# A change to a kernel

A Trainium2 kernel in raw Bass. Each change is traced through the code before it is run; then its result is given, and at the end why.

## The inputs

From the reference program:

~~~python
D_MODEL = 1024
BATCH = 1
SEQ = 512
DEPTH = 2
GRID_W = 64
CTX_LEN = 256
N_MIXERS = 2
N_ATT = (DEPTH + 1) // 2
N_RWKV = DEPTH // 2
HEAD_DIM = 64
ATT_Q_HEADS = D_MODEL // HEAD_DIM
ATT_KV_HEADS = ATT_Q_HEADS // 4
ATT_GROUP = ATT_Q_HEADS // ATT_KV_HEADS
WINDOW = 128
BLOCK = 128
ROPE_BASE = 10000.0
RWKV_HEADS = D_MODEL // HEAD_DIM
DECAY_LORA = 64
ICLR_LORA = 64
GATE_LORA = 128
D_FF = 4 * D_MODEL
NORM_EPS = 1e-6
GN_EPS = 64e-5
NEG_INF = -1e30
F32 = jnp.float32
PLE_DIM = 256
N_EVEN = (DEPTH + 1) // 2
N_ODD = DEPTH // 2
DA_HEADS = 4
DA_HEAD_DIM = 64
DA_V_DIM = 2 * DA_HEAD_DIM
DA_QK_WIDTH = DA_HEADS * 2 * DA_HEAD_DIM
DA_WIDTH = DA_HEADS * DA_V_DIM
HG_HEADS = 4
HG_KDIM = 128
HG_VDIM = 128
HG_KWIDTH = HG_HEADS * HG_KDIM
HG_WIDTH = HG_HEADS * HG_VDIM
HG_CHUNK = 64
DL_HEADS = 16
DL_HEAD_DIM = D_MODEL // DL_HEADS
DL_PAIRS = ((128, 1), (512, 4), (2048, 16))
FFN_DIM = 4 * D_MODEL
ROPE_THETA = 500000.0
ROT_DIM = 64 // 4
ALPHA = (2 * DEPTH) ** 0.25
def setup_inputs(seed=0):
    out = dict(first_inputs(seed))
    for name, value in second_inputs(seed + 1).items():
        if name != "x":
            out[name + "_2"] = value
    return out
def setup_inputs(seed=0):
    import zlib
    import numpy as np
    out = dict(_drawn_inputs(seed))
    spreads = {}
    factors = {'ada_b': 2.792,
     'att_q_gain': 8.0,
     'att_k_gain': 8.0,
     'att_sink': 8.0,
     'rwkv_w1': 5.484,
     'rwkv_w2': 5.829,
     'rwkv_gn_g': 3.213,
     'rwkv_gn_b': 46.947,
     'da_lambda_2': 5.601,
     'da_subln_g_2': 64.0,
     'hg_lb_logits_2': 26.859,
     'hg_norm_g_2': 64.0,
     'ple_norm_g_2': 4.297,
     'ln1_g_2': 4.101,
     'ln1_b_2': 4.279,
     'ln2_g_2': 4.182,
     'ln2_b_2': 4.528}
    for name, (base, spread) in spreads.items():
        noise = np.random.default_rng([zlib.crc32(name.encode()), seed]).standard_normal(out[name].shape)
        drawn = base * np.exp(spread * noise) if base else spread * noise
        out[name] = jnp.asarray(drawn.astype(out[name].dtype))
    for name, factor in factors.items():
        out[name] = (out[name] * factor).astype(out[name].dtype)
    return out
~~~

## The kernel

This version passes the check below. Parts that the changes do not touch are left out, as marked.

~~~python
# ... lines 1 to 4 stand in the diff
P = 128
F32 = mybir.dt.float32
F32R = mybir.dt.float32r
ALU = mybir.AluOpType
ACT = mybir.ActivationFunctionType
AX = mybir.AxisListType
MUL, ADD, SUB, MAX, MIN = ALU.mult, ALU.add, ALU.subtract, ALU.max, ALU.min
T = 512
TC = 256
TT = T + TC
CH = 64
RING = 3
# ... lines 17 to 22 left out
def _vec_layout():
    at = 0
    for name, n in [("adab0", 48), ("adab1", 48), ("n10", 8), ("n11", 8), ("n20", 8), ("n21", 8),
                    ("qg", 1), ("kg", 1), ("sink", 16), ("mu", 48), ("w0", 16), ("a0", 8), ("kk", 8),
                    ("ka", 8), ("rk", 8), ("gng", 8), ("gnb", 8), ("c", 16),
                    ("ln1g0", 8), ("ln1b0", 8), ("ln2g0", 8), ("ln2b0", 8), ("plg0", 8),
                    ("ln1g1", 8), ("ln1b1", 8), ("ln2g1", 8), ("ln2b1", 8), ("plg1", 8),
                    ("subg", 1), ("hgg", 1), ("lb", 8), ("lam", 4), ("e6", 1), ("e5", 1), ("egn", 1),
# ... lines 31 to 34 left out
NVEC = _vec_layout()
class Sig:
# ... lines 37 to 39 left out
    def up(self, *key, by=1):
        self.n += by
        assert not self.final or self.value[key] == self.n, (self.name, key)
        self.value[key] = self.n
        return self.sem, by
    def at(self, *key):
        assert not self.final or key in self.value, (self.name, key)
        return self.sem, self.value.get(key, 1)
    def all(self):
        return self.sem, max(self.value.values(), default=1)
# ... lines 50 to 93 left out
PANELS = _panels()
PIDX = {key: n for n, (key, _, _) in enumerate(PANELS)}
# ... lines 96 to 98 left out
    for p, (_, stage, kc) in enumerate(PANELS):
# ... lines 100 to 110 left out
UNITS, PUNITS, FIRST = _units()
def program(nc, ins, out_d, scratch):
    ctx = ExitStack()
    uid = [0]
    def alloc(stack, shape, dt=F32, name="t"):
        uid[0] += 1
        return stack.enter_context(nc.sbuf_tensor(f"{name}{uid[0]}", shape, dt))
    sigs = []
    def sig(name):
        sigs.append(Sig(ctx, nc, name))
        return sigs[-1]
# ... lines 122 to 124 left out
    B = [ctx.enter_context(nc.psum_tensor(f"ps{i}", [P, 512], F32)) for i in range(8)]
    CST = alloc(ctx, [P, 5, P], name="cst")
# ... lines 127 to 130 left out
    ADA = alloc(ctx, [P, 2, 6, 8, 2], name="ada")
# ... lines 132 to 135 left out
    ID, ONES, BONES = CST[:, 0, :], CST[:, 1, :], CST[:, 2, :]
# ... lines 137 to 141 left out
    def vec(name, i=0, n=1, rows=slice(0, P)):
        a = VCOLS[name][0] + i
        return VEC[rows, a:a + n]
    MAIN, CTX = (0, T, 0), (T, TC, 1)
    BOTH = [MAIN, CTX]
    w_in = [sig(f"panel_in{i}") for i in range(RING)]
# ... lines 148 to 150 left out
    def sp_panels(e, upto):
        while sent[0] <= upto:
            p = sent[0]
            if p >= RING:
                if PANELS[p - RING][2] == 0:
                    e.wait_ge(*raw_at(p - RING))
                else:
                    e.wait_ge(*w_lo.at(PUNITS[p - RING][-1]))
            e.dma_start(RW[p % RING][:, :], ins["w"][p]).then_inc(*w_in[p % RING].up(p, by=16))
            sent[0] += 1
# ... lines 161 to 167 left out
    def act_hi(e, u):
        p, kc, m, _, held, _ = UNITS[u]
        w = RW[p % RING][:, :].rearrange("p (k n) -> p k n", k=kc)[:, :, m * P:m * P + P]
        if m == 0:
            e.wait_ge(*w_in[p % RING].at(p))
        if held is not None:
            e.wait_ge(*unit_done[PANELS[UNITS[held][0]][1]].at("unit", held))
        e.activation(unit(u)[0][:, 0:kc, :], w, ACT.Copy).then_inc(*w_hi.up(u))
    def dve_lo(e, u):
        p, kc, m, _, _, _ = UNITS[u]
        w = RW[p % RING][:, :].rearrange("p (k n) -> p k n", k=kc)[:, :, m * P:m * P + P]
        hi, lo = unit(u)
        e.wait_ge(*w_hi.at(u))
        e.tensor_tensor(lo[:, 0:kc, :], w, hi[:, 0:kc, :].bitcast(F32), SUB).then_inc(*w_lo.up(u))
    def pe_tile(e, u, out, x):
        kc = UNITS[u][1]
        hi, lo = unit(u)
# ... lines 185 to 194 left out
    SG = alloc(stS, [P, 2, T], name="sg")
# ... lines 196 to 208 left out
    def start_act(e):
# ... lines 210 to 218 left out
        e.activation(SC[:, :, :], vec("c", 0, 16).rearrange("p (k c) -> p k c", c=2), ACT.Exp,
                     scale=-1.0).then_inc(*sc_ac.up("exp"))
# ... lines 221 to 276 left out
    class Norm:
# ... lines 278 to 313 left out
        def rate(self, e, s):
            r = self.sums(s)
            e.wait_ge(*self.mm.at(s))
            e.activation(r, B[self.banks[s]][:, 0:self.segs[s][1]], ACT.Ln, scale=1.0 / 1024,
                         bias=vec("e6")).then_inc(*self.ac.up("ln", s))
            e.wait_ge(*self.ac.at("ln", s))
            e.activation(r, r, ACT.Exp, scale=-0.5).then_inc(*self.ac.up("r", s))
        def act_step(self, e, i):
            if i < len(self.steps):
# ... lines 323 to 325 left out
                e.activation(q, q, ACT.Identity, scale=MOD[:, self.layer, self.which, k, c:c + 1],
                             bias=ADA[:, self.layer, 3 * self.which, k, c:c + 1]).then_inc(*self.ac.up("mod", s, k))
# ... lines 328 to 361 left out
    SQ, QR = n0.Q[0:2], n0.Q[2:4]
# ... lines 363 to 382 left out
        o, n, _ = BOTH[s]
# ... lines 384 to 386 left out
    def hsrc(hi, lo, sg):
        return lambda k: (hi[:, k, sg[0]:sg[0] + sg[1]], lo[:, k, sg[0]:sg[0] + sg[1]])
# ... lines 389 to 432 left out
    def qkv_pe(e):
        def norm(t):
# ... lines 435 to 478 left out
    def qkv_act(e):
        def norm(t):
# ... lines 481 to 488 left out
        for t, (m, s) in enumerate(QTILES):
            n = BOTH[s][1]
            q, sq = QR[t % 2][:, 0:n], SQ[t % 2][:, 0:n]
# ... lines 492 to 531 left out
    def qkv_dve(e):
# ... lines 533 to 541 left out
        def rope(t):
            if QTILES[t][1] == 1:
                return
            q, sq, d = QR[t % 2][:, :], SQ[t % 2][:, :], qk_dst(t)
# ... lines 546 to 639 left out
    def att_act(e):
        def scores(n):
            for j, (i, i0, b0, cnt) in enumerate(ATILES[n]):
# ... lines 643 to 648 left out
                e.activation(S4[n % 3][:, i, i0 * P:(i0 + cnt) * P], B[t % 4][:, 0:cnt * P], ACT.Copy,
                             scale=0.125).then_inc(*at_ac.up("score", t))
# ... lines 651 to 763 left out
        def __init__(self, u0, mm, ac, dv, src, segs, add, tail, then, ready=None):
# ... lines 765 to 811 left out
    def gated(layer, part):
        def add(e, m, sg, b):
            d = res(m, sg)
            return e.scalar_tensor_tensor(out=d, in0=b, scalar=ADA[:, layer, part, m, sg[2]:sg[2] + 1], in1=d,
                                          op0=MUL, op1=ADD)
        return add
# ... lines 818 to 825 left out
        def __init__(self, stage, src, segs, st, HH, HL, gate, alpha, tick, norm, tail=None, then=(), bank_read=None):
# ... lines 827 to 917 left out
                    e.tensor_tensor(r, r, r, MUL).then_inc(*self.dv.up("sq", f))
# ... lines 919 to 951 left out
    n1.hi, n1.lo = HH0, HL0
# ... lines 953 to 979 left out
    FE, BON, YS = scratch["fe"], scratch["bon"], scratch["ys"]
# ... lines 981 to 994 left out
    NB = alloc(stF, [P, 24], name="nb")
# ... lines 996 to 1010 left out
    MIXES = [(1, BOTH, 1, 0), (4, BOTH, 1, 1), (5, [MAIN], 2, 2), (0, [MAIN], 8, 4), (2, BOTH, 8, 12), (3, BOTH, 8, 20)]
# ... lines 1012 to 1014 left out
        o, n, _ = sg
# ... lines 1016 to 1024 left out
    def alone(e, s):
        if s.n:
            e.wait_ge(*s.now())
    def feat_pe(e):
        after(e, mlp0.dv)
        for s, sg in enumerate(BOTH):
# ... lines 1031 to 1034 left out
        def tile(g, i, s):
            t = FT_ORDER.index((g, i, s))
            mu, segs, nu, u0 = MIXES[g]
# ... lines 1038 to 1041 left out
            hi, lo = unit(u)
# ... lines 1043 to 1082 left out
        def bonus(m):
# ... lines 1084 to 1107 left out
    def feat_act(e):
        after(e, mlp0.mm, mlp0.dv, ad_dv)
        for s, sg in enumerate(BOTH):
# ... lines 1111 to 1118 left out
        for s, sg in enumerate(BOTH):
            o, n, c = sg
            for k in range(8):
                e.wait_ge(*fn_dv.at("mul", s, k))
                e.activation(H[:, k, o:o + n], H[:, k, o:o + n], ACT.Identity, scale=MOD[:, 1, 0, k, c:c + 1],
                             bias=ADA[:, 1, 0, k, c:c + 1]).then_inc(*fn_ac.up("h", s, k))
# ... lines 1125 to 1128 left out
        def mix(g):
            mu, segs, nu, u0 = MIXES[g]
# ... lines 1131 to 1163 left out
        for i in range(8):
# ... lines 1165 to 1167 left out
            for q in range(4 * i, 4 * i + 4):
# ... lines 1169 to 1173 left out
                e.activation(TM[j][:, 0:n], B[4 + q % 2][:, 0:n], ACT.Sigmoid,
                             bias=NB[:, 8 * d + m:8 * d + m + 1]).then_inc(*ft_ac.up("dec", q))
# ... lines 1176 to 1254 left out
    def feat_dve(e):
        after(e, mlp0.mm)
        for s, sg in enumerate(BOTH):
# ... lines 1258 to 1261 left out
        for s, sg in enumerate(BOTH):
# ... lines 1263 to 1275 left out
        def mix(g):
            mu, segs, nu, u0 = MIXES[g]
# ... lines 1278 to 1339 left out
        for t in range(18):
            if 0 < t < 17:
                kfloor(t - 1)
            if t < 16:
# ... lines 1344 to 1348 left out
                e.tensor_scalar(TM[j + 1][:, 0:n], TM[j][:, 0:n], vec("kk", m), None, MUL).then_inc(*ft_dv.up("kk", t))
# ... lines 1350 to 1356 left out
        for t in range(16):
# ... lines 1358 to 1360 left out
            else:
                e.wait_ge(*ft_ac.at("evac", 5, m, s))
                e.wait_ge(*ft_ac.at("bonus", m))
# ... lines 1364 to 1371 left out
    def feat_sp(e):
        e.wait_ge(*fn_dv.at("mul", 0, 7))
        e.dma_start(XSAVE, X[:, :, :]).then_inc(*x_out.up("x", by=16))
        sp_panels(e, PIDX["r", 0])
        for i in range(8):
            sp_panels(e, min(PIDX["r", 0] + (i + 4) // 2, PIDX["kr", 0] + 1))
            e.wait_ge(*ft_ac.at("evac", 3, i, 0))
            e.dma_start(fe_dst(1, i, MAIN), BS[:, i, :].rearrange("p (c t) -> p c t", t=CH)).then_inc(*r_out.up(i, by=16))
# ... lines 1380 to 1385 left out
            for s, (o, n, _) in enumerate(BOTH):
                e.wait_ge(*ft_ac.at("at", i, s))
                e.dma_start(ATS[i, :, o:o + n], TM[8 + s][:, 0:n]).then_inc(*at_out[s].up(i, by=16))
        def rates(t):
# ... lines 1390 to 1392 left out
            if t > 2:
                e.wait_ge(*ft_dv.at("gate", t - 3))
# ... lines 1395 to 1400 left out
        for t in range(16):
            m, s = KV[t]
            n, j = BOTH[s][1], 4 * (t % 3)
            sp_panels(e, PIDX["kr", 0] + (m + 5) // 2)
# ... lines 1405 to 1407 left out
                    "p (c t) -> p c t", t=CH)).then_inc(*tm_out[j + x].up("k", t, by=16))
            if t < 13:
                rates(t + 3)
        for t in range(16):
            m, s = KV[t]
            n = BOTH[s][1]
            sp_panels(e, PIDX["vr", 0] + min(3, (m + 5) // 2))
            e.wait_ge(*ft_ac.at("evac", 5, m, s))
            e.dma_start(fe_dst(6, m, BOTH[s]), TM[t % 12][:, 0:n].rearrange(
                "p (c t) -> p c t", t=CH)).then_inc(*tm_out[t % 12].up("v", t, by=16))
            if s == 0:
                e.wait_ge(*ft_dv.at("bon", m))
# ... lines 1420 to 1437 stand in the diff
    x_room = [X[:, 2 * j:2 * j + 2, :].rearrange("p a (h n) -> p (a h) n", n=CH) for j in range(4)]
    UV = [[x_room[0], x_room[1]], [x_room[2], x_room[3]]]
    BT = [[alloc(stW, [P, 16, CH], name="bt") for _ in range(2)] for _ in range(2)]
    XA = [alloc(stW, [P, 8, CH], name="xa") for _ in range(2)]
    XT = [[alloc(stW, [P, 8, CH], name="xt") for _ in range(2)] for _ in range(2)]
    QQ = [alloc(stW, [P, 8, CH], name="qq") for _ in range(2)]
    ZZ = [alloc(stW, [P, 8, CH], name="zz") for _ in range(2)]
    SS = [alloc(stW, [P, 8, CH], name="ss") for _ in range(2)]
    YY = [alloc(stW, [P, 8, CH], name="yy") for _ in range(2)]
    IN16 = alloc(stW, [P, 16, 16], name="in16")
    RI = alloc(stW, [P, 16, 16], name="ri")
    RT = alloc(stW, [P, 16, 16], name="rt")
    TP = alloc(stW, [P, 16, 16], name="tp")
    ZERO = GX[2][:, :, :].rearrange("p h n -> p (h n)")[:, 0:1040]
    stW.close()
    sn_mm, sn_ac, sn_dv = [[sig(f"scan_{x}{d}") for d in range(2)] for x in ("mm", "act", "dve")]
    sn_po = sig("scan_pool")
# ... lines 1455 to 1460 stand in the diff
    NCH = 12
# ... lines 1462 to 1467 stand in the diff
            if new:
                yield from (("g", d, i + 2, 4) for d in range(2))
            if i >= 0:
                yield from (("z", d, i, 1) for d in range(2))
                yield from (("u", d, i, 1) for d in range(2))
                if i < NCH - 1:
                    yield from (("s", d, i, 1) for d in range(2))
                if is_main(i):
                    yield from (("y", d, i, 1) for d in range(2))
            if new:
                yield from (("bt", d, i + 2, 2) for d in range(2))
            for d in range(2):
# ... lines 1480 to 1489 left out
    SPLACE = {tile: n for n, tile in enumerate(STILES)}
    def sbank(*tile):
        return B[SPLACE[tile] % 8]
    def sbank_free(e, *tile):
        if SPLACE[tile] >= 8:
            seg, d, i, k = STILES[SPLACE[tile] - 8]
            if seg in ("bt", "v", "z", "y", "u"):
                e.wait_ge(*sn_ac[d].at(seg, i, k))
            if seg not in ("bt", "v", "z", "y"):
                e.wait_ge(*sn_dv[d].at(seg, i, k))
    def half(par):
        return slice(64 * par, 64 * par + 64)
    fl = lambda b: b[:, :].rearrange("p (a t) -> p a t", t=CH)
# ... lines 1503 to 1508 left out
    def scan_pe(e):
        scan_start(e)
        for seg, d, i, _ in SEGS:
            mm, ac, dv = sn_mm[d], sn_ac[d], sn_dv[d]
            ar, bk, G, uv, bt, xa, xt, qq = (AR[d][i % 3], BK[d], GG[d][i % 3], UV[d][i % 2], BT[d][i % 2], XA[d],
# ... lines 1514 to 1516 left out
            if seg == "g":
                n2 = 2 if is_main(i) else 1
                e.wait_ge(*dv.at("tilde", i))
# ... lines 1520 to 1576 left out
            elif seg == "z":
# ... lines 1578 to 1582 left out
                e.wait_ge(*(dv.at("state", i - 1) if i else sn_set.at("s", d)))
# ... lines 1584 to 1602 left out
            else:
# ... lines 1604 to 1606 left out
                if i == NCH - 1:
# ... lines 1608 to 1612 left out
    def chunk_done(e, d, i):
        e.wait_ge(*sn_mm[d].at("y" if is_main(i) else "s", i))
    def scan_act(e):
# ... lines 1616 to 1621 left out
        def gates(d, i):
            e.wait_ge(*sn_dv[d].at("f", i))
            if i > 0:
                e.wait_ge(*sn_dv[d].at("tilde", i - 1))
            e.activation(EP[d][:, :, :], EM[d][:, :, :], ACT.Exp, scale=-DECAY).then_inc(*sn_ac[d].up("ep", i))
            e.activation(EM[d][:, :, :], EM[d][:, :, :], ACT.Exp, scale=DECAY).then_inc(*sn_ac[d].up("em", i))
        def b2(d, i):
            e.wait_ge(*sn_dv[d].at("b", i))
            if i > 0:
                e.wait_ge(*sn_mm[d].at("bt", i - 1))
            e.activation(BK[d][:, :, 2, :], BK[d][:, :, 0, :], ACT.Copy).then_inc(*sn_ac[d].up("b2", i))
        def load(d, i):
            c, first = CHUNKS[d][i], 1 if CHUNKS[d][i] < 8 else 2
            if i > 0:
                e.wait_ge(*sn_dv[d].at("tilde", i - 1))
            if i > 1:
                e.wait_ge(*sn_mm[d].at("v", i - 2, 1))
            e.dma_start(LD[d][:, 4 * d, :, :], FE[c, :, 5 * d, :, :]).then_inc(*sn_d[d].up(i, by=16))
            e.dma_start(LD[d][:, first - d:5 - d, :, :], FE[c, :, first:5, :, :]).then_inc(*sn_ld[d].up(i, by=16))
            e.dma_start(VV[d][i % 2][:, :, :], FE[c, :, 6, :, :]).then_inc(*sn_v[d][i % 2].up(i, by=16))
        def z(d, i):
            e.wait_ge(*sn_mm[d].at("z", i))
            if i > 0:
                e.wait_ge(*sn_mm[d].at("u", i - 1))
            e.activation(ZZ[d][:, :, :], fl(sbank("z", d, i, 0)), ACT.Copy).then_inc(*sn_ac[d].up("z", i, 0))
        def u(d, i):
            e.wait_ge(*sn_mm[d].at("u", i))
            e.activation(UV[d][i % 2][half(0), 0:16:2, :], fl(sbank("u", d, i, 0))[half(0), :, :], ACT.Copy).then_inc(
# ... lines 1650 to 1655 stand in the diff
        def bt(d, i):
            e.wait_ge(*sn_mm[d].at("bt", i))
            for par in range(2):
                e.activation(BT[d][i % 2][:, par:16:2, :], fl(sbank("bt", d, i, par)), ACT.Copy).then_inc(
                    *sn_ac[d].up("bt", i, par))
        def v(d, i):
            for hf in range(2):
                src = sbank("v", d, i, hf)[0:64, :].rearrange("p (j a c) -> p j a c", j=4, a=2)
                e.wait_ge(*sn_mm[d].at("v", i, hf))
                e.activation(UV[d][i % 2][0:64, 8 * hf + 1:8 * hf + 8:2, :], src[:, :, 1, :], ACT.Copy).then_inc(
                    *sn_ac[d].up("vo", i, hf))
                e.activation(UV[d][i % 2][64:128, 8 * hf:8 * hf + 8:2, :], src[:, :, 0, :], ACT.Copy).then_inc(
                    *sn_ac[d].up("v", i, hf))
        for i in range(-3, NCH):
            new, next_ = 0 <= i + 2 < NCH, i + 3 < NCH
# ... lines 1671 to 1682 left out
            for d in range(2):
                if is_main(i):
# ... lines 1685 to 1688 left out
            if next_:
                b2(0, i + 3)
            if new:
                if i > 0:
                    chunk_done(e, 0, i)
                    chunk_done(e, 1, i)
                v(0, i + 2)
                v(1, i + 2)
            if next_:
                b2(1, i + 3)
    def scan_dve(e):
        scan_start(e)
# ... lines 1701 to 1706 stand in the diff
            F = EM[d]
            e.wait_ge(*sn_d[d].at(i))
            if i > 0:
                e.wait_ge(*sn_dv[d].at("tilde", i - 1))
            e.tensor_scalar(F[:, :, 0:1], D[:, :, MID:MID + 1], -1.0, None, MUL).then_inc(*sn_dv[d].up("f0", i))
            e.tensor_tensor(F[:, :, 1:CH + 1], D, D[:, :, MID:MID + 1].broadcast_to([P, 8, CH]), SUB).then_inc(
                *sn_dv[d].up("f", i))
        def tilde(d, i, part):
            L = [LD[d][:, j, :, :] for j in range(5)]
            r, k, kk, b = L[1:5] if d == 0 else L[0:4]
            ar, bk, fx = AR[d][i % 3], BK[d], FX[d][i % 3]
            past, now = slice(0, CH), slice(1, CH + 1)
            up, down = EP[d], EM[d]
            ga, gr, gb = ((up[:, :, past], up[:, :, now], down[:, :, now]) if d == 0 else
                          (down[:, :, now], down[:, :, past], up[:, :, past]))
            if part == 0:
                e.wait_ge(*sn_ac[d].at("em", i))
# ... lines 1724 to 1726 left out
                if i > 0:
                    e.wait_ge(*sn_mm[d].at("bt", i - 1))
                    e.wait_ge(*sn_ac[d].at("b2", i - 1))
                e.tensor_tensor(bk[:, :, 0, :], gb, b, MUL).then_inc(*sn_dv[d].up("b", i))
                e.tensor_tensor(ar[:, :, 0, :], ga, kk, MUL).then_inc(*sn_dv[d].up("a", i))
                return
            e.tensor_tensor(bk[:, :, 1, :], gb, k, MUL).then_inc(*sn_dv[d].up("k", i))
            if is_main(i):
                e.tensor_tensor(ar[:, :, 1, :], gr, r, MUL).then_inc(*sn_dv[d].up("r", i))
            first, last = (down[:, :, 0], up[:, :, CH]) if d == 0 else (up[:, :, CH], down[:, :, 0])
            e.tensor_copy(fx[:, 0, :], first).then_inc(*sn_dv[d].up("fx0", i))
            e.tensor_copy(fx[:, 1, :], last).then_inc(*sn_dv[d].up("tilde", i))
        def u(d, i):
            e.wait_ge(*sn_mm[d].at("u", i))
            e.tensor_copy(UV[d][i % 2][half(1), 1:16:2, :], fl(sbank("u", d, i, 0))[half(1), :, :]).then_inc(
                *sn_dv[d].up("u", i, 0))
        def s(d, i):
            S, g = SS[d], GS[d]
            if i:
                e.wait_ge(*sn_dv[d].at("state", i - 1))
            e.tensor_tensor(g[:, :], FX[d][i % 3][:, 1, :], FX[d][(i + 1) % 3][:, 0, :], MUL).then_inc(*sn_dv[d].up("gs", i))
            chunk_done(e, d, i)
            e.tensor_tensor(S[:, :, :], S[:, :, :], fl(sbank("s", d, i, 0)), ADD).then_inc(*sn_dv[d].up("s", i, 0))
            e.wait_ge(*sn_dv[d].at("s", i, 0))
            e.tensor_tensor(S[:, :, :], S[:, :, :], g[:, :].unsqueeze(2).broadcast_to([P, 8, CH]), MUL).then_inc(
                *sn_dv[d].up("state", i))
        def g(d, i):
            n2 = P if is_main(i) else CH
# ... lines 1755 to 1757 left out
            elif i == 2:
                e.wait_ge(*sn_zero.all())
            for hf in range(2):
                e.wait_ge(*sn_mm[d].at("g", i, hf))
                for par in range(2):
                    h0 = 8 * hf + par
                    e.tensor_tensor(GG[d][i % 3][:, h0:h0 + 7:2, 0:n2],
                                    sbank("g", d, i, 2 * hf + par)[:, :].rearrange("p (j n) -> p j n", j=4)[:, :, 0:n2],
                                    MG[:, d:d + 1, 0:n2].broadcast_to([P, 4, n2]), MUL).then_inc(
                                        *sn_dv[d].up("g", i, 2 * hf + par))
        def q(d, i, seg):
            e.wait_ge(*sn_mm[d].at(seg, i))
            if seg == "q4" and i > 0:
                e.wait_ge(*sn_mm[d].at("x5", i - 1))
            if seg == "q5":
                e.wait_ge(*sn_mm[d].at("x4", i))
            lev = int(seg[1]) - 4
            e.tensor_tensor(QQ[d][:, :, :], fl(sbank(seg, d, i, 0)), ML[:, 1 - d, lev:lev + 1, :].broadcast_to([P, 8, CH]),
                            MUL).then_inc(*sn_dv[d].up(seg, i, 0))
        def x4(d, i):
            e.wait_ge(*sn_mm[d].at("x4a", i))
            e.tensor_tensor(XA[d][:, :, :], XA[d][:, :, :], fl(sbank("x4", d, i, 0)), ADD).then_inc(*sn_dv[d].up("x4", i, 0))
            e.wait_ge(*sn_mm[d].at("x4", i))
            e.tensor_tensor(XT[d][i % 2][:, :, :], XT[d][i % 2][:, :, :], fl(sbank("x4", d, i, 1)), ADD).then_inc(
# ... lines 1782 to 1816 left out
    def scan_pool(e):
        scan_start(e)
        e.wait_ge(*sn_tab.all())
        for i in range(NCH):
# ... lines 1821 to 1828 left out
            for j in range(1, 15):
                n = 15 - j
                alone(e, sn_po)
                e.tensor_tensor(TP[:, 0:n, 0:j], RI[:, j + 1:16, j:j + 1].broadcast_to([P, n, j]),
                                RI[:, j:j + 1, 0:j].broadcast_to([P, n, j]), MUL).then_inc(*sn_po.up("tp", i, j))
                alone(e, sn_po)
                e.tensor_tensor(RI[:, j + 1:16, 0:j], RI[:, j + 1:16, 0:j], TP[:, 0:n, 0:j], ADD).then_inc(
                    *sn_po.up("ri", i, j))
            alone(e, sn_po)
            e.tensor_copy(RT[:, :, :], RI[:, :, :].rearrange("p a b -> p b a")).then_inc(*sn_po.up("rt", i))
    def scan_sp(e):
        scan_start(e)
        e.wait_ge(*sn_set.at("zero"))
        for n, t in enumerate((IR, IT)):
            e.dma_start(t.rearrange("d a p n -> (d a p) n"), ZERO[:, :]).then_inc(*sn_zero.up(n, by=16))
        def blocks_out(d, i):
            e.wait_ge(*sn_dv[d].at("g", i, 3))
# ... lines 1846 to 1850 left out
        def inverses(i):
            e.wait_ge(*sn_po.at("ri", i, 14))
            e.wait_ge(*sn_zero.all())
# ... lines 1854 to 1860 left out
            for d in range(2):
                if i > 0:
                    e.wait_ge(*sn_mm[d].at("q5", i - 1))
                    e.wait_ge(*sn_dv[d].at("x4", i - 1, 0))
                if i > 1:
                    e.wait_ge(*sn_mm[d].at("u", i - 2))
                for par in range(2):
                    e.dma_start(XA[d][half(par), :, :], heads((IR, IT)[d], d, par)).then_inc(
                        *sn_x[d].up("xa", i, par, by=16))
                    e.dma_start(XT[d][i % 2][half(par), :, :], heads((IT, IR)[d], d, par)).then_inc(
                        *sn_x[d].up(*((i,) if par else ("xt", i)), by=16))
        def gather(i):
            e.wait_ge(*sn_a.at("out", i))
            if i > 0:
                e.wait_ge(*sn_po.at("r1", i - 1))
            e.dma_start(IN16[:, :, :], blocks(IA)).then_inc(*sn_g.up(i, by=16))
        for i in range(-3, NCH):
            if 0 <= i + 2 < NCH:
# ... lines 1879 to 1885 stand in the diff
                        *sn_y[d].up(i, by=16))
# ... lines 1887 to 2007 stand in the diff
    n2 = Norm("norm2", stM, res, HH1, HL1, [MAIN], 1, 1, (6,), [(k, 0) for k in range(8)])
# ... lines 2009 to 2015 stand in the diff
    def mlp1_act(e):
        n2.rate(e, 0)
        for i in range(9):
            n2.act_step(e, i)
            if i == 1:
                act_hi(e, mlp1.u0 + 1)
            if i == 5:
                act_hi(e, mlp1.u0 + 2)
        mlp1.act(e)
    def mlp1_dve(e):
        for i in range(10):
            n2.dve_step(e, i)
            if i == 1:
                dve_lo(e, mlp1.u0 + 1)
            if i == 6:
                dve_lo(e, mlp1.u0 + 2)
        mlp1.dve(e)
    class LayerNorm:
        def __init__(self, name, Q, A, M, R, g, b, hi, lo):
            self.mm, self.ac, self.dv = sig(name + "_sum"), sig(name + "_act"), sig(name + "_dve")
            self.Q, self.A, self.M, self.R = Q, A, M, R
            self.g, self.b, self.hi, self.lo = g, b, hi, lo
        def tile_act(self, e, i, ready):
            pass
        def tile_dve(self, e, i, ready):
# ... lines 2041 to 2043 left out
            if i > 1:
                e.wait_ge(*self.dv.at("sum", i - 1))
            e.tensor_tensor(self.A[:, :], X[:, 0, :] if i == 1 else self.A[:, :], X[:, i, :], ADD).then_inc(
                *self.dv.up("sum", i))
        def total(self, e):
            e.wait_ge(*self.dv.at("sum", 7))
            e.matmul(B[6][:, :], ONES, self.A[:, :], start=True, stop=True).then_inc(*self.mm.up("mean"))
        def squares(self, e):
            for k in range(8):
                e.wait_ge(*self.ac.at("sq", k))
                e.matmul(B[7][:, :], ONES, self.Q[k % 3][:, :], start=k == 0, stop=k == 7).then_inc(*self.mm.up(k))
        def act_rate(self, e):
            e.wait_ge(*self.mm.at("mean"))
            e.activation(self.M[:, :], B[6][:, :], ACT.Copy, scale=1.0 / 1024).then_inc(*self.ac.up("mean"))
            for k in range(8):
# ... lines 2059 to 2061 left out
                e.activation(self.Q[k % 3][:, :], X[:, k, :], ACT.Square).then_inc(*self.ac.up("sq", k))
            e.wait_ge(*self.mm.at(7))
            e.activation(self.R[:, :], B[7][:, :], ACT.Ln, scale=1.0 / 1024, bias=vec("e5")).then_inc(*self.ac.up("ln"))
            e.wait_ge(*self.ac.at("ln"))
            e.activation(self.R[:, :], self.R[:, :], ACT.Exp, scale=-0.5).then_inc(*self.ac.up("r"))
        def act_step(self, e, k):
            if k < 8:
                e.wait_ge(*self.dv.at("mul", k))
                e.activation(X[:, k, :], X[:, k, :], ACT.Identity, scale=vec(self.g, k),
                             bias=vec(self.b, k)).then_inc(*self.ac.up("x", k))
# ... lines 2072 to 2074 left out
        def dve_mean(self, e):
            e.wait_ge(*self.ac.at("mean"))
            for k in range(8):
                e.tensor_tensor(X[:, k, :], X[:, k, :], self.M[:, :], SUB).then_inc(*self.dv.up("sub", k))
        def dve_step(self, e, k):
            if k == 0:
                e.wait_ge(*self.ac.at("r"))
            if k < 8:
                e.wait_ge(*self.ac.at("sq", k))
                e.tensor_tensor(X[:, k, :], X[:, k, :], self.R[:, :], MUL).then_inc(*self.dv.up("mul", k))
            if k > 1:
                j = k - 2
                e.wait_ge(*self.ac.at("hi", j))
                e.tensor_tensor(self.lo[:, j, :], X[:, j, :], self.hi[:, j, :].bitcast(F32),
                                SUB).then_inc(*self.dv.up("lo", j))
# ... lines 2090 to 2108 left out
    class Ffn:
        def __init__(self, l, dv):
# ... lines 2111 to 2116 left out
            A, M, R = [alloc(st, [P, T], name="l" + x) for x in "amr"]
# ... lines 2118 to 2291 left out
    AAS = [[alloc(stE, [P, CH], name="aa") for _ in range(2)] for _ in range(2)]
# ... lines 2293 to 2301 left out
    mlp1.tail = Parts(ev_ac, ev_dv, EXH, EXL)
# ... lines 2303 to 2327 left out
    def ev_half(e, t, h):
        hi, lo = unit(EU + t)
# ... lines 2330 to 2651 left out
    def even_dve(e):
# ... lines 2653 to 2766 left out
        def head(h, s):
# ... lines 2768 to 2771 left out
            def intra(c):
                A, bk = AAS[x][c // 2 % 2], hbank(h, "a", c)
# ... lines 2774 to 2850 left out
            e.tensor_tensor(EXL[:, k, :], EOM[:, k, :], EXH[:, k, :].bitcast(F32), SUB).then_inc(*ev_dv.up("lo", k))
# ... lines 2852 to 2855 left out
            e.tensor_tensor(EXL[:, k, :], EOM[:, k, :], EXH[:, k, :].bitcast(F32), SUB).then_inc(*ev_po.up("lo", k))
    stO = ExitStack()
# ... lines 2858 to 3063 left out
            e.tensor_tensor(OXL[:, k, :], OOM[:, k, :], OXH[:, k, :].bitcast(F32), SUB).then_inc(*od_dv.up("lo", k))
# ... lines 3065 to 3225 left out
def lay_out(inp):
    f = np.float32
    g = {k: np.asarray(v) for k, v in inp.items()}
    vec = np.zeros((P, NVEC), f)
# ... lines 3230 to 3320 left out
def kernel(**inputs):
# ... lines 3322 to 3330 left out
    scratch = {
        "fe": nc.dram_tensor("s_fe", (12, P, 7, 8, CH), dt, kind="Internal").ap(),
        "at": nc.dram_tensor("s_at", (8, P, TT), dt, kind="Internal").ap(),
        "bon": nc.dram_tensor("s_bon", (P, 8, T), dt, kind="Internal").ap(),
# ... lines 3335 to 3337 left out
        "it": nc.dram_tensor("s_it", (2, 2, 32, 1040), dt, kind="Internal").ap(),
        "ys": nc.dram_tensor("s_ys", (2, 8, P, 8 * CH), dt, kind="Internal").ap(),
# ... lines 3340 to 3346 left out
~~~

## The check

Each version is built for the chip and then run in the instruction-level simulator with its race detector on. The run must end, and the outputs must be finite and agree with the reference within bounds. A version can fail by a data race, a semaphore race, a deadlock, NaN or inf, wrong values, a read of memory that it has not written, or a refusal by the build. The simulator fills memory that was never written with NaN and refuses most reads of bytes that still belong to an earlier tile.

## Change 1, to the kernel above

~~~diff
--- before.py
+++ after.py
@@ -1,4 +1,5 @@
 from contextlib import ExitStack
+import math
 import numpy as np
 import concourse.bass as bass
 from concourse import mybir
@@ -1420,18 +1421,27 @@
                 e.dma_start(BON[:, m, :], BS[:, m, :]).then_inc(*bon_out.up(m, by=16))
     stC.close()
     IA, IR, IT = scratch["ia"], scratch["ir"], scratch["it"]
+    stL = ExitStack()
+    LATE = alloc(stL, [P, 12320], name="late")
+    CM = alloc(stL, [P, P], name="cm")
+    def late(at, *shape):
+        x = LATE[:, at:at + math.prod(shape)]
+        return x.rearrange("p (a b) -> p a b", a=shape[0]) if len(shape) == 2 else x.rearrange(
+            "p (a b c) -> p a b c", a=shape[0], b=shape[1])
+    LD = [late(2560 * d, 5, 8, CH) for d in range(2)]
+    EP = [late(5120 + 520 * d, 8, CH + 1) for d in range(2)]
+    EM = [late(6160 + 520 * d, 8, CH + 1) for d in range(2)]
+    VV = [[late(7200 + 1024 * d + 512 * j, 8, CH) for j in range(2)] for d in range(2)]
+    BK = [late(9248 + 1536 * d, 8, 3, CH) for d in range(2)]
+    YA = [late(4096 * d, 8, 8, CH) for d in range(2)]
+    BO = late(8192, 8, T)
     stW = ExitStack()
     MG = alloc(stW, [P, 2, P], name="mg")
     ML = alloc(stW, [P, 2, 2, CH], name="ml")
     EYE = alloc(stW, [P, 16, 16], name="eye")
-    LD = [alloc(stW, [P, 5, 8, CH], name="ld") for _ in range(2)]
-    VV = [[alloc(stW, [P, 8, CH], name="vv") for _ in range(2)] for _ in range(2)]
-    EP = [alloc(stW, [P, 8, CH + 1], name="ep") for _ in range(2)]
-    EM = [alloc(stW, [P, 8, CH + 1], name="em") for _ in range(2)]
     FX = [[alloc(stW, [P, 2, 8], name="fx") for _ in range(3)] for _ in range(2)]
     GS = [alloc(stW, [P, 8], name="gs") for _ in range(2)]
     AR = [[alloc(stW, [P, 8, 2, CH], name="ar") for _ in range(3)] for _ in range(2)]
-    BK = [alloc(stW, [P, 8, 3, CH], name="bk") for _ in range(2)]
     panel_room = [w[:, :].rearrange("p (h n) -> p h n", n=P) for w in RW]
     GX = [alloc(stW, [P, 16, P], name="gg") for _ in range(3)]
     GG = [panel_room, [x[:, :, :] for x in GX]]
@@ -1455,6 +1465,7 @@
     sn_ld, sn_y, sn_x = [[sig(f"scan_{x}{d}") for d in range(2)] for x in ("in", "y_stored", "inv_in")]
     sn_v = [[sig(f"scan_v{d}_{j}") for j in range(2)] for d in range(2)]
     sn_d = [sig(f"scan_decays_in{d}") for d in range(2)]
+    rd_bo, rd_y = sig("bonus_in"), [sig(f"y_in{d}") for d in range(2)]
     sn_a, sn_g, sn_r = sig("blocks_out"), sig("blocks_in"), sig("inverses_out")
     sn_set, sn_tab, sn_zero, x_back = sig("scan_set"), sig("scan_tables"), sig("scan_zeroed"), sig("x_back")
     CHUNKS = [[8, 9, 10, 11] + list(range(8)), [11, 10, 9, 8] + list(range(7, -1, -1))]
@@ -1462,6 +1473,12 @@
     MID = CH // 2 - 1
     def is_main(i):
         return i >= 4
+    def is_late(i):
+        return i >= NCH - 2
+    def late_free(e):
+        for d in range(2):
+            e.wait_ge(*sn_dv[d].at("tilde", NCH - 1))
+            e.wait_ge(*sn_mm[d].at("v", NCH - 1, 1))
     def scan_order():
         for i in range(-2, NCH):
             new, mid = i + 2 < NCH, 0 <= i + 1 < NCH
@@ -1650,6 +1667,11 @@
                 *sn_ac[d].up("u", i, 0))
         def y(d, i):
             e.wait_ge(*sn_mm[d].at("y", i))
+            if is_late(i):
+                late_free(e)
+                e.activation(YA[d][:, CHUNKS[d][i], :, :], fl(sbank("y", d, i, 0)), ACT.Copy).then_inc(
+                    *sn_ac[d].up("y", i, 0))
+                return
             if i > 4:
                 e.wait_ge(*sn_y[d].at(i - 1))
             e.activation(YY[d][:, :, :], fl(sbank("y", d, i, 0)), ACT.Copy).then_inc(*sn_ac[d].up("y", i, 0))
@@ -1701,6 +1723,8 @@
         e.memset(ZERO[:, :], 0.0).then_inc(*sn_set.up("zero"))
         for d in range(2):
             e.memset(SS[d][:, :, :], 0.0).then_inc(*sn_set.up("s", d))
+        e.scalar_tensor_tensor(out=CM[:, :], in0=BONES, scalar=-1.0 / 64, in1=ID, op0=MUL,
+                               op1=ADD).then_inc(*sn_set.up("cm"))
         e.wait_ge(*sn_tab.all())
         def gates(d, i):
             D = LD[d][:, 4 * d, :, :]
@@ -1879,7 +1903,14 @@
                 blocks_out(0, i + 2)
                 blocks_out(1, i + 2)
                 gather(i + 2)
-            if is_main(i):
+            if i == NCH - 2:
+                late_free(e)
+                e.dma_start(BO[:, :, :], BON).then_inc(*rd_bo.up("bonus", by=16))
+                for d, c in enumerate((0, 2)):
+                    e.wait_ge(*sn_y[d].at(i - 1))
+                    e.dma_start(YA[d][:, c:c + 6, :, :], YS[d, c:c + 6].rearrange("c p (a t) -> p c a t", t=CH)).then_inc(
+                        *rd_y[d].up("y", by=16))
+            if is_main(i) and not is_late(i):
                 for d in range(2):
                     e.wait_ge(*sn_ac[d].at("y", i, 0))
                     e.dma_start(YS[d, CHUNKS[d][i]].rearrange("p (a t) -> p a t", t=CH), YY[d][:, :, :]).then_inc(
@@ -1887,121 +1918,126 @@
             if 0 <= i + 2 < NCH:
                 inverses(i + 2)
     stO = ExitStack()
-    TR = [[alloc(stO, [P, T], name="tr") for _ in range(2)] for _ in range(4)]
-    YA = [alloc(stO, [P, 8, 8, CH], name="ya") for _ in range(2)]
-    BO = alloc(stO, [P, 8, T], name="bo")
+    TA = [alloc(stO, [P, T], name="ta") for _ in range(6)]
+    TB = [alloc(stO, [P, T], name="tb") for _ in range(4)]
     split_buffers("wor", stO)
     RH, RL = alloc(stO, [P, 8, T], F32R, "oh"), alloc(stO, [P, 8, T], F32R, "ol")
     stO.close()
+    stL.close()
     stS.close()
-    rd_in, rd_mm, rd_ac, rd_dv, rd_po = [sig("read_" + x) for x in ("in", "mm", "act", "dve", "pool")]
+    rd_mm, rd_ac, rd_dv, rd_po = [sig("read_" + x) for x in ("mm", "act", "dve", "pool")]
     raw_read[PIDX["g2"]] = (rd_mm, ("gate", 15))
     unit_done["wor"] = rd_mm
     v3 = lambda z: z[:, :].rearrange("p (c t) -> p c t", t=CH)
-    def rbank(n, p):
-        return B[(12 * (n // 4) + 4 * p + n % 4) % 8]
+    def cbank(n):
+        return B[(n + 2) % 3]
+    def vbank(n):
+        return B[3 + n % 2]
+    def gbank(n):
+        return B[5 + n % 3]
     def scan_end(e):
         after(e, *sn_mm, *sn_ac, *sn_dv, sn_po, *sn_y, *sn_x)
-    def rbank_read(e, n, p):
-        x = 12 * (n // 4) + 4 * p - 8
-        if x < 0:
-            return
-        m, q = 4 * (x // 12) + n % 4, x % 12 // 4
-        e.wait_ge(*(rd_ac.at("ln", m) if q == 1 else rd_dv.at("mean" if q == 0 else "gate", m)))
-    def tr_free(e, n):
-        if n > 3:
-            m = (n - 4) // 2
-            e.wait_ge(*rd_dv.at("lo", m))
     def read_sp(e):
         scan_end(e)
+        sp_panels(e, PIDX["wor", 1])
         e.dma_start(X[:, :, :], XSAVE).then_inc(*x_back.up("x", by=16))
-        for d in range(2):
-            e.dma_start(YA[d][:, :, :, :], YS[d].rearrange("c p (a t) -> p c a t", t=CH)).then_inc(*rd_in.up("y", d, by=16))
-        e.dma_start(BO[:, :, :], BON).then_inc(*rd_in.up("bonus", by=16))
     def read_pool(e):
-        scan_end(e)
-        e.wait_ge(*rd_in.all())
-        for n in range(16):
-            tr_free(e, n)
-            alone(e, rd_po)
-            e.tensor_copy(v3(TR[n % 4][0]), YA[n % 2][:, :, n // 2, :]).then_inc(*rd_po.up(n))
+        e.wait_ge(*rd_bo.at("bonus"))
+        e.tensor_tensor(BO[:, :, :], BO[:, :, :], vec("gnb", 0, 8).unsqueeze(2).broadcast_to([P, 8, T]),
+                        ADD).then_inc(*rd_po.up("bias"))
+        for n in range(17):
+            if n < 16:
+                a = TA[n % 6]
+                e.wait_ge(*rd_dv.at("norm", n))
+                alone(e, rd_po)
+                e.tensor_tensor(a[:, :], a[:, :], BO[:, n // 2, :], ADD).then_inc(*rd_po.up("bonus", n))
+            if n > 0 and n % 2 == 0:
+                a0, a1 = TA[(n - 2) % 6], TA[(n - 1) % 6]
+                e.wait_ge(*rd_dv.at("gate", n - 1))
+                alone(e, rd_po)
+                e.tensor_tensor(a0[:, :], a0[:, :], a1[:, :], ADD).then_inc(*rd_po.up("sum", n // 2 - 1))
     def read_pe(e):
         scan_end(e)
+        for d in range(2):
+            e.wait_ge(*rd_y[d].at("y"))
+        e.wait_ge(*sn_set.at("cm"))
         p = PIDX["g2"]
         WG = RW[p % RING]
-        e.wait_ge(*w_in[p % RING].at(p))
-        for q in range(4):
-            for n in range(4 * q, 4 * q + 4):
-                rbank_read(e, n, 0)
-                e.wait_ge(*rd_po.at(n))
-                e.matmul(rbank(n, 0)[:, :], BONES, TR[n % 4][0][:, :], start=True, stop=True).then_inc(*rd_mm.up("mean", n))
-            for n in range(4 * q, 4 * q + 4):
-                rbank_read(e, n, 1)
+        for i in range(18):
+            n = i
+            if n < 16:
+                if n > 2:
+                    e.wait_ge(*rd_dv.at("norm", n - 3))
+                e.matmul(v3(cbank(n)), CM[:, :], YA[n % 2][:, :, n // 2, :], start=True, stop=True).then_inc(
+                    *rd_mm.up("center", n))
+            n = i - 1
+            if 0 <= n < 16:
+                if n > 1:
+                    e.wait_ge(*rd_ac.at("ln", n - 2))
                 e.wait_ge(*rd_ac.at("sq", n))
-                e.matmul(rbank(n, 1)[:, :], BONES, TR[n % 4][1][:, :], start=True, stop=True).then_inc(*rd_mm.up("var", n))
-            for n in range(4 * q, 4 * q + 4):
+                e.matmul(vbank(n)[:, :], BONES, TB[n % 4][:, :], start=True, stop=True).then_inc(*rd_mm.up("var", n))
+            n = i - 2
+            if n >= 0:
                 m, d = n // 2, n % 2
-                rbank_read(e, n, 2)
-                e.matmul(rbank(n, 2)[:, :], WG[:, d * 1024 + m * P:d * 1024 + m * P + P], SG[:, d, :], start=True,
+                if n > 2:
+                    e.wait_ge(*rd_dv.at("gate", n - 3))
+                if n == 0:
+                    e.wait_ge(*w_in[p % RING].at(p))
+                e.matmul(gbank(n)[:, :], WG[:, d * 1024 + m * P:d * 1024 + m * P + P], SG[:, d, :], start=True,
                          stop=True).then_inc(*rd_mm.up("gate", n))
-        e.wait_ge(*rd_dv.at("lo", 7))
         pj_wor.pe(e)
     def read_act(e):
         scan_end(e)
-        for u in range(2):
-            act_hi(e, FIRST["wor"] + u)
-        for q in range(4):
-            for n in range(4 * q, 4 * q + 4):
-                a, b = TR[n % 4]
-                e.wait_ge(*rd_dv.at("mean", n))
-                tr_free(e, n)
-                e.activation(b[:, :], a[:, :], ACT.Square).then_inc(*rd_ac.up("sq", n))
-            for n in range(4 * q, 4 * q + 4):
-                b = TR[n % 4][1]
+        for i in range(21):
+            n = i
+            if n < 16:
+                e.wait_ge(*rd_mm.at("center", n))
+                if n > 3:
+                    e.wait_ge(*rd_dv.at("norm", n - 4))
+                e.activation(TB[n % 4][:, :], cbank(n)[:, :], ACT.Square).then_inc(*rd_ac.up("sq", n))
+            n = i - 1
+            if 0 <= n < 16:
+                b = TB[n % 4]
                 e.wait_ge(*rd_mm.at("var", n))
-                e.activation(b[:, :], rbank(n, 1)[:, :], ACT.Ln, scale=1.0 / 64, bias=vec("egn")).then_inc(*rd_ac.up("ln", n))
+                e.activation(b[:, :], vbank(n)[:, :], ACT.Ln, scale=1.0 / 64, bias=vec("egn")).then_inc(*rd_ac.up("ln", n))
                 e.wait_ge(*rd_ac.at("ln", n))
                 e.activation(b[:, :], b[:, :], ACT.Exp, scale=-0.5).then_inc(*rd_ac.up("r", n))
-            for n in range(4 * q, 4 * q + 4):
-                a = TR[n % 4][0]
-                e.wait_ge(*rd_dv.at("norm", n))
-                e.activation(a[:, :], a[:, :], ACT.Identity, scale=vec("gng", n // 2), bias=vec("gnb", n // 2)).then_inc(
-                    *rd_ac.up("aff", n))
-            for n in range(4 * q + 1, 4 * q + 4, 2):
-                a0 = TR[(n - 1) % 4][0]
-                e.wait_ge(*rd_dv.at("sum", n))
-                e.activation(RH[:, n // 2, :], a0[:, :], ACT.Copy).then_inc(*rd_ac.up("hi", n // 2))
+            n = i - 4
+            if n > 0 and n % 2:
+                e.wait_ge(*rd_po.at("sum", n // 2))
+                e.activation(RH[:, n // 2, :], TA[(n - 1) % 6][:, :], ACT.Copy).then_inc(*rd_ac.up("hi", n // 2))
+            if i in (5, 8):
+                act_hi(e, FIRST["wor"] + (0 if i == 5 else 1))
         pj_wor.act(e)
     def read_dve(e):
         scan_end(e)
-        for u in range(2):
-            dve_lo(e, FIRST["wor"] + u)
-        e.wait_ge(*rd_in.all())
-        for q in range(4):
-            for n in range(4 * q, 4 * q + 4):
-                a = TR[n % 4][0]
-                e.wait_ge(*rd_mm.at("mean", n))
-                e.scalar_tensor_tensor(out=a[:, :], in0=rbank(n, 0)[:, :], scalar=-1.0 / 64, in1=a[:, :], op0=MUL,
-                                       op1=ADD).then_inc(*rd_dv.up("mean", n))
-            for n in range(4 * q, 4 * q + 4):
-                a, b = TR[n % 4]
+        for i in range(2, 21):
+            n = i - 2
+            if n < 16:
+                b = TB[n % 4]
                 e.wait_ge(*rd_ac.at("r", n))
-                e.tensor_tensor(a[:, :], a[:, :], b[:, :], MUL).then_inc(*rd_dv.up("norm", n))
-            for n in range(4 * q, 4 * q + 4):
-                a, m = TR[n % 4][0], n // 2
-                e.wait_ge(*rd_ac.at("aff", n))
-                e.tensor_tensor(a[:, :], a[:, :], BO[:, m, :], ADD).then_inc(*rd_dv.up("bonus", n))
+                if n > 5:
+                    e.wait_ge(*rd_dv.at("lo", (n - 6) // 2))
+                e.scalar_tensor_tensor(out=TA[n % 6][:, :], in0=cbank(n)[:, :], scalar=vec("gng", n // 2), in1=b[:, :],
+                                       op0=MUL, op1=MUL).then_inc(*rd_dv.up("norm", n))
+            n = i - 5
+            if n > 0 and n % 2:
+                m = n // 2
+                e.wait_ge(*rd_ac.at("hi", m))
+                e.tensor_tensor(RL[:, m, :], TA[(n - 1) % 6][:, :], RH[:, m, :].bitcast(F32), SUB).then_inc(
+                    *rd_dv.up("lo", m))
+            n = i - 3
+            if 0 <= n < 16:
+                a = TA[n % 6]
+                e.wait_ge(*rd_po.at("bonus", n))
                 e.wait_ge(*rd_mm.at("gate", n))
-                e.wait_ge(*rd_dv.at("bonus", n))
-                e.tensor_tensor(a[:, :], a[:, :], rbank(n, 2)[:, :], MUL).then_inc(*rd_dv.up("gate", n))
-                if n % 2:
-                    a0 = TR[(n - 1) % 4][0]
-                    e.wait_ge(*rd_dv.at("gate", n))
-                    e.tensor_tensor(a0[:, :], a0[:, :], a[:, :], ADD).then_inc(*rd_dv.up("sum", n))
-                    e.wait_ge(*rd_ac.at("hi", m))
-                    e.tensor_tensor(RL[:, m, :], a0[:, :], RH[:, m, :].bitcast(F32), SUB).then_inc(*rd_dv.up("lo", m))
+                e.tensor_tensor(a[:, :], a[:, :], gbank(n)[:, :], MUL).then_inc(*rd_dv.up("gate", n))
+            if i in (6, 9):
+                dve_lo(e, FIRST["wor"] + (0 if i == 6 else 1))
         e.wait_ge(*x_back.at("x"))
         pj_wor.dve(e)
+    def wor_ready(s, k):
+        return rd_dv.at("lo", k) if k else rd_dv.at("norm", 13)
     stM = ExitStack()
     split_buffers("mlp1", stM)
     HH1, HL1 = alloc(stM, [P, 8, T], F32R, "hh"), alloc(stM, [P, 8, T], F32R, "hl")
@@ -2009,7 +2045,7 @@
     EU = FIRST["even"]
     mlp1 = Mlp("mlp1", res, [MAIN], stM, HH1, HL1, lambda m, sg: ADA[:, 1, 5, m, 0:1], None, None, n2, None, (EU, EU + 1))
     stM.close()
-    pj_wor = Proj(FIRST["wor"], rd_mm, rd_ac, rd_dv, lambda sg: hsrc(RH, RL, sg), [MAIN], gated(1, 2), n2, (mlp1.u0,))
+    pj_wor = Proj(FIRST["wor"], rd_mm, rd_ac, rd_dv, lambda sg: hsrc(RH, RL, sg), [MAIN], gated(1, 2), n2, (mlp1.u0,), wor_ready)
     def mlp1_pe(e):
         n2.total(e, 0)
         mlp1.pe(e)
~~~

### Trace

1. The hunks in order.
- `import math` serves `late`.
- `LATE` [P, 12320] and `CM` [P, 128] go into a new stack `stL`. `LD`, `EP`, `EM`, `VV` and `BK` become views of `LATE`, and `YA` and `BO` overlay them.
- The old allocations of those five are removed.
- New semaphores are `rd_bo` and `rd_y[0..1]`; new helpers are `is_late` and `late_free`.
- `y` for i = 10 and 11 writes `YA` directly instead of `YY`.
- DVE builds `CM` and increments `sn_set`.
- SP at i = 10 loads `BO` and six chunks of each `YA`, and stores to `YS` only for i = 4..9.
- The read stage is rewritten: `TA` x6, `TB` x4, banks 0-2, 3-4 and 5-7, and Pool takes the bonus and the pair sum.
- `pj_wor` gains `wor_ready`.

2. Layout. `LD` fills 0..5120, `EP` 5120..6160, `EM` 6160..7200, `VV` 7200..9248, `BK` 9248..12320. `YA[0]` is 0..4096, `YA[1]` 4096..8192, `BO` 8192..12288. The five old buffers summed to 5120+1040+1040+2048+3072 = 12320 words, so the scan phase grows only by `CM`, 512 bytes. The read phase goes from 4096+8192+4096 = 16384 words to 12448+5120 = 17568, a growth of 4736 bytes; its full total is not printed, but its visible parts are smaller than the scan phase's 37904 words of `stL` plus `stW`. All views are indexed with the ranks the old tensors had.

3. Does `late_free` release everything under `YA` and `BO`? It waits `tilde` 11 and `v` 11,1 for both d. `tilde` is the last DVE increment of a chunk, after the reads of `LD`, `EP` and `EM`; ACT's `em` precedes it. `VV` is read by the `v` matmuls. `BK` is read by `b2`, `g` and `bt`; of these `b` for the next chunk waits `bt` and `b2`, and `bt` is the last reader. `scan_order` yields `bt` under `if new` before the `for d in range(2)` whose body is left out; ACT also drains `v` last. The position of `v` on PE is therefore not printed. The Trainium skill (PSUM page) says matmuls start and complete in program order, so `v` after `bt` covers `BK`. The visible order supports this.

4. Can `late_free` block? ACT meets it at i = 10. At i = 9, `new` is true, since 11 < 12, and `v(0, 11)`, `v(1, 11)` already waited on those matmuls. `g` 11 on PE waits `tilde` 11 and is yielded at i = 9. SP has no `inverses` left after i = 9, where it handled 11. No wait points forward.

5. Are all `YA` chunks written once? `CHUNKS[0][10..11]` = 6, 7; the DMA for d = 0 takes c = 0..5. `CHUNKS[1][10..11]` = 1, 0; the DMA for d = 1 takes 2..7. Stores for i = 4..9 give chunks 0..5 and 7..2, matching. `e.wait_ge(*sn_y[d].at(i - 1))` asks for all six stores, 96, before `YS` is read. `y(10)` returns before its former `sn_y` wait, and it no longer writes `YY`. PE waits both `rd_y`, and `scan_end` includes `sn_ac` for chunks 10 and 11.

6. `CM` = `ID` - `BONES`/64, symmetric, so the matmul gives y minus the 64-row mean. It is written by DVE in the scan, and PE waits `sn_set.at("cm")`. The `sn_set` increments shown all come from DVE, and the new one follows both `s` increments, so the values 1 to 3 stay. The moving operand is [P, 8, 64] and the output 512 fp32, one bank.

7. Algebra. Before: (norm·gng + gnb + bonus)·gate, summed over d. Now DVE makes center·gng·r, Pool adds `BO` + gnb, DVE multiplies by the gate and Pool adds the pair. The bias is added to `BO` once, and both directions read it. The result is the same. DVE's `norm` has one PSUM tensor input, and Pool touches only SBUF.

8. Banks. `cbank` runs 2, 0, 1. Center 3 reuses bank 2 after `norm` 0, which follows `r` 0 and so `sq` 0. A middle trip, center 9, waits `norm` 6; center 15 waits `norm` 12. `vbank` var 2 waits `ln` 0. `gbank` gate 3 waits `rd_dv` gate 0. Each reuse follows the last reader, with ACT and DVE ordered on the shared centre bank.

9. Slots. `TB[n % 4]`: `sq` 4 waits `norm` 0, which implies var 0 and `r` 0. `TA[n % 6]`: `norm` 6 waits `lo` 0, and `lo` 0 follows `hi` 0, Pool sum 0 and gates 0 and 1. `norm` 15 waits `lo` 4, issued at i = 14, before `norm` 15 at i = 17. Pool's in-place reads after `bias` go through `alone`, so `BO` after `bias` is ordered.

10. Is there a cycle? For pair m, gate 2m+1 is at DVE i = 2m+4, after `norm` 2m+2. Pool's trip 2m+2 needs exactly those two, then sums. ACT's `hi` m is at i = 2m+5; its earlier `sq` 2m+5 needs center 2m+5, needing `norm` 2m+2. DVE's `lo` m is at i = 2m+6, and `norm` 2m+3 before it needs `r` 2m+3 from ACT i = 2m+4. With m = 7: gate 15 at i = 18, Pool trip 16, `hi` at 19, `lo` at 20, all inside the ranges. `act_hi` at 5 and 8 precedes `dve_lo` at 6 and 9. The chain advances.

11. Panels. `sp_panels(e, PIDX["wor", 1])` follows `scan_end`, so `GG`'s use of `RW` has ended. A 2048-wide panel and `RING = 3` fit g2, wor 0 and wor 1; the panel list itself is left out. `x_back` follows, needed only at `pj_wor.dve`.

12. `wor_ready`: does `norm` 13 at k = 0 cover the data and a bank? `lo` 0 is DVE i = 6, before `norm` 13 at i = 15, so the k = 0 operand is ready; k = 1..7 wait their own `lo`. `cbank(13)` is bank 0. `lo` 7 at i = 20 follows `norm` 15 and gate 15, so every other bank is free after the first tile. `Proj`'s bank numbering and its use of `ready` are left out; `norm` 13 fits a first tile in bank 0.

13. Later reuse by `stM`. ACT reaches `pj_wor.act` after `hi` 7, hence after Pool sum 7, gate 15 and center 15, so `LATE`, `CM`, `TA`, `TB` and `SG` are drained. `RH` and `RL` move up by 4736 bytes, away from the low `stM` buffers.

14. Forecast. No printed line leads to a failure. The riskiest access is the `BO` DMA over `BK` and `VV` at i = 10, closed by `late_free`'s `e.wait_ge(*sn_mm[d].at("v", NCH - 1, 1))` given `bt` before `v` on PE. Next is the first `wor` bank, closed by `rd_dv.at("norm", 13)`. A pass is expected, with a race as the main residual risk.

Verdict before the run: it passes the check (chance of passing: 79 in 100).

### Result

The version passed the check. It also gave the right result on a Trainium2 chip.

## Why change 1 passed

A near version failed with a semaphore race:

~~~text
SemaphoreRace: Pool (I-36775) waits for semaphore $182 read_in >= 16, which can be met by SP (I-37810) (incremented it to 16) and also by SP (I-37814) (incremented it to 48): on hardware the wait may pass after either.
~~~

From that version to this one:

~~~diff
--- before.py
+++ after.py
@@ -1466,5 +1466,5 @@
     sn_v = [[sig(f"scan_v{d}_{j}") for j in range(2)] for d in range(2)]
     sn_d = [sig(f"scan_decays_in{d}") for d in range(2)]
-    rd_in = sig("read_in")
+    rd_bo, rd_y = sig("bonus_in"), [sig(f"y_in{d}") for d in range(2)]
     sn_a, sn_g, sn_r = sig("blocks_out"), sig("blocks_in"), sig("inverses_out")
     sn_set, sn_tab, sn_zero, x_back = sig("scan_set"), sig("scan_tables"), sig("scan_zeroed"), sig("x_back")
@@ -1906,9 +1906,9 @@
             if i == NCH - 2:
                 late_free(e)
-                e.dma_start(BO[:, :, :], BON).then_inc(*rd_in.up("bonus", by=16))
+                e.dma_start(BO[:, :, :], BON).then_inc(*rd_bo.up("bonus", by=16))
                 for d, c in enumerate((0, 2)):
                     e.wait_ge(*sn_y[d].at(i - 1))
                     e.dma_start(YA[d][:, c:c + 6, :, :], YS[d, c:c + 6].rearrange("c p (a t) -> p c a t", t=CH)).then_inc(
-                        *rd_in.up("y", d, by=16))
+                        *rd_y[d].up("y", by=16))
             if is_main(i) and not is_late(i):
                 for d in range(2):
@@ -1943,5 +1943,5 @@
         e.dma_start(X[:, :, :], XSAVE).then_inc(*x_back.up("x", by=16))
     def read_pool(e):
-        e.wait_ge(*rd_in.at("bonus"))
+        e.wait_ge(*rd_bo.at("bonus"))
         e.tensor_tensor(BO[:, :, :], BO[:, :, :], vec("gnb", 0, 8).unsqueeze(2).broadcast_to([P, 8, T]),
                         ADD).then_inc(*rd_po.up("bias"))
@@ -1959,5 +1959,6 @@
     def read_pe(e):
         scan_end(e)
-        e.wait_ge(*rd_in.at("y", 1))
+        for d in range(2):
+            e.wait_ge(*rd_y[d].at("y"))
         e.wait_ge(*sn_set.at("cm"))
         p = PIDX["g2"]
~~~

Three SP loads run at i = 10 with no wait on each other's completion: `BO`, `YA[0]`, `YA[1]`. `read_pool` no longer calls `scan_end`, so its only guard before it rewrites `BO` is `e.wait_ge(*rd_bo.at("bonus"))`. That wait holds because `rd_bo` is incremented by one DMA only, to 16; each `rd_y[d]` likewise, and PE waits for both.

In the near version all three loads raised `read_in`, to 16, 32 and 48. The message shows Pool waiting for 16 while SP increments to 16 and to 48 can both meet it; likely I-37810 is the `BO` load and I-37814 the `YA[1]` load. The PE wait there asked for the total, 48, and is not the one named.

The rule comes from the message, and the Trainium skill's DMA page gives the chip's reason: a DMA's up to 16 engines post their increments independently, so two DMAs in flight on one semaphore can fill a count of 16 before the first has fully landed. Pool could then have added gnb to parts of `BO` not yet loaded (on a chip, not run).

Bytes are safe because `late_free(e)` stands before the loads, so `LD` to `BK` are drained; that PE runs `bt` 11 before `v` 11 rests on left-out lines.

The trace in hindsight. The pass was reached mainly through steps 3 to 5 and 8 to 10: drained overlay, chunk coverage, banks, slots and no cycle. The near version's danger was not tested: step 5 only says "PE waits both `rd_y`", and no step counts Pool's wait on `rd_bo` or asks why three semaphores are used.

Step 3 is false in "`tilde` is the last DVE increment of a chunk": `g`, `q4`, `x4`, `u` and `state` increment `sn_dv[d]` later; `tilde` is the last of the function `tilde`, which suffices for `LD`, `EP` and `EM`.

Step 13 is false for `TA`: `lo` 7 on DVE first waits `hi` 7 and then reads `TA[(n - 1) % 6]`, which is `TA[2]`, so ACT's reaching `pj_wor.act` after `hi` 7 does not show that `TA` is drained; the lines that keep a later write off it are left out.

Steps 3, 11, 12 and 13 leaned on left-out lines: the place of `v` on PE, the panel list, `Proj`'s banks and the `stM` placement. The result settles those doubts for this program.

To carry over. When several DMA loads are issued without waiting for each other and a consumer needs only one of them, check that the semaphore it waits on is raised by that load alone, or that every other increment of it is ordered before that load and counted by the wait, or is ordered after that wait or after that load's increment, or that it waits for the total of all of them.
